# A change to a kernel

A Trainium2 kernel in Tile. Each change is traced through the code before it is run; then its result is given, and at the end why.

## The inputs

From the reference program:

~~~python
D_MODEL = 1024
BATCH = 1
SEQ = 256
DEPTH = 2
CHUNK = 64
Q_BLOCK = 128
HEAD_DIM = 64
FOX_HEADS = 8
FOX_DIM = FOX_HEADS * HEAD_DIM
GLA_HEADS = 4
GLA_DK = 64
GLA_DV = 128
GLA_QK = GLA_HEADS * GLA_DK
GLA_V = GLA_HEADS * GLA_DV
GLA_RANK = 16
GLA_TAU = 16.0
MIX_WIDTH = FOX_DIM + GLA_V
IN_COLS = 3 * FOX_DIM + FOX_HEADS + 2 * GLA_QK + 2 * GLA_V + GLA_RANK
S5_GROUP = 16
S5_GROUPS = D_MODEL // S5_GROUP
S5_STATE = 64
D_FF = 2816
N_EXPERTS = 8
TOP_K = 2
EXPERT_FF = 2816
N_EVEN = (DEPTH + 1) // 2
N_ODD = DEPTH // 2
EPS = 1e-6
N_MIXERS = 2
D_PLE = 256
RMS_EPS = 1e-6
SSD_EXPAND = 2
SSD_D_INNER = SSD_EXPAND * D_MODEL
SSD_HEAD_DIM = 64
SSD_HEADS = SSD_D_INNER // SSD_HEAD_DIM
SSD_GROUPS = 8
SSD_D_STATE = 128
SSD_CONV = 5
SSD_CHUNK = 128
SSD_BC = SSD_GROUPS * SSD_D_STATE
SSD_CONV_DIM = SSD_D_INNER + 4 * SSD_BC
SSD_IN_DIM = SSD_D_INNER + SSD_CONV_DIM + 2 * SSD_HEADS
GRID_W = 64
NA_HEAD_DIM = 64
NA_HEADS = D_MODEL // NA_HEAD_DIM
NA_WIN_ROWS = 8
def setup_inputs(seed=0):
    out = dict(first_inputs(seed))
    for name, value in second_inputs(seed + 1).items():
        if name != "x":
            out[name + "_2"] = value
    return out
def setup_inputs(seed=0):
    import zlib
    import numpy as np
    out = dict(_drawn_inputs(seed))
    spreads = {}
    factors = {'e_gla_b2': 8.0,
     'e_gla_norm': 3.807,
     'o_norm_mix': 6.099,
     'o_mod_mix_b': 3.305,
     'o_lam_re': 64.0,
     'o_log_dt': 2.887,
     'o_b_re': 3.283,
     'o_c_re': 2.778,
     'o_c_im': 3.23,
     'ffn1_norm_2': 4.876,
     'mix_norm_2': 2.843,
     'ffn2_norm_2': 7.508,
     'ple_norm_2': 58.613,
     'ple_post_norm_2': 44.857,
     'ssd_d_2': 64.0,
     'ssd_norm_2': 3.977,
     'na_q_norm_2': 28.363,
     'na_k_norm_2': 28.62,
     'na_rpb_2': 64.0,
     'ssd_conv_b_2': 5.815}
    for name, (base, spread) in spreads.items():
        noise = np.random.default_rng([zlib.crc32(name.encode()), seed]).standard_normal(out[name].shape)
        drawn = base * np.exp(spread * noise) if base else spread * noise
        out[name] = __import__('jax').numpy.asarray(drawn.astype(out[name].dtype))
    for name, factor in factors.items():
        out[name] = (out[name] * factor).astype(out[name].dtype)
    return out
~~~

## The kernel

This version passes the check below. Parts that the changes do not touch are left out, as marked.

~~~python
import math
from contextlib import ExitStack, nullcontext
import numpy as np
import concourse.bacc as bacc
import concourse.bass as bass
import concourse.tile as tile
from concourse import mybir
F32 = mybir.dt.float32
FR = mybir.dt.float32r
I32 = mybir.dt.int32
U8 = mybir.dt.uint8
U32 = mybir.dt.uint32
AF = mybir.ActivationFunctionType
OP = mybir.AluOpType
AX = mybir.AxisListType
T = 256
D = 1024
KD = 8
FF = 2816
SEG = 256
NSEG = FF // SEG
# ... lines 22 to 27 stand in the diff
        ("gla_b2", "e_gla_b2", 2), ("final", "final_norm", 8), ("dskip", "o_d_skip", 8), ("b_omix", "o_mod_mix_b", 24),
        ("b_offn", "o_mod_ffn_b", 24), ("n_f1", "ffn1_norm_2", 16), ("n_mix", "mix_norm_2", 16), ("n_f2", "ffn2_norm_2", 16),
        ("n_ple", "ple_norm_2", 16), ("ple_post", "ple_post_norm_2", 16), ("conv_b", "ssd_conv_b_2", 48),
        ("ssd_norm", "ssd_norm_2", 16), ("conv_w", "ssd_conv_w_2", 240), ("ssd_d", None, 16), ("q_norm", None, 1),
        ("k_norm", None, 1), ("dt_bias", None, 1), ("a_log", None, 1), ("fox_fb", None, 1)]
NVEC = sum(n for _, _, n in VECS)
def lay_out(inp):
    inp = {k: np.asarray(v) for k, v in inp.items()}
    def part(w, k=None):
        return w.reshape(-1, 128, w.shape[-1]).transpose(1, 0, 2)
    def cut(w, ranges):
        return np.stack([part(np.concatenate([w[:, a:b] for a, b in r], 1)) for r in ranges])
    def every(w, width=256):
        return cut(w, [[(a, a + width)] for a in range(0, w.shape[1], width)])
    def tok(w, c0):
        return np.stack([part(w[s * 512:(s + 1) * 512, c0:c0 + 512]) for s in range(2)])
    f = np.float32
    o = {}
    o["x"] = part(inp["x"][0].T)
    special = {"ssd_d": np.repeat(inp["ssd_d_2"][0], 64), "q_norm": np.tile(inp["na_q_norm_2"][0], 2),
               "k_norm": np.tile(inp["na_k_norm_2"][0], 2)}
    for n, key in (("dt_bias", "ssd_dt_bias_2"), ("a_log", "ssd_a_log_2")):
        special[n] = np.concatenate([inp[key].reshape(-1), np.zeros(64, f)])
    fb = special["fox_fb"] = np.zeros(128, f)
    fb[0:8] = fb[32:40] = inp["e_fox_fb"][0]
    o["vecs"] = np.concatenate([(inp[key].reshape(-1) if key else special[n]).reshape(-1, 128).T for n, key, _ in VECS], 1)
# ... lines 54 to 58 left out
    o["e_fv"], o["e_gv"] = tok(w, 1024), tok(w, 2056)
    ws = np.zeros((D, 80), f)
# ... lines 61 to 66 left out
    for n in ("o_exp_gate", "o_exp_up"):
        o[n] = np.stack([every(w) for w in inp[n][0]])
    for n in ("ffn1_w_gu_2", "ffn2_w_gu_2", "ple_w_gate_2"):
        o[n] = np.stack([every(w) for w in inp[n]])
# ... lines 71 to 75 left out
    o["s5_lam"] = np.stack([pair(inp["o_lam_re"][0])[..., 0], pair(inp["o_lam_im"][0])[..., 0],
                            pair(np.repeat(inp["o_log_dt"][0][:, None], 64, 1))[..., 0]], 1)
    o["s5_b"] = np.stack([pair(inp["o_b_re"][0]), pair(inp["o_b_im"][0])], 1)
    o["s5_c"] = np.stack([pair(inp[n][0].transpose(0, 2, 1)) for n in ("o_c_re", "o_c_im")], 1)
    o["ple_p"] = np.stack([part(p[0].T) for p in inp["p_2"]])
# ... lines 81 to 88 left out
    o["na_qkv"] = np.stack([tok(w, c0 + 512 * half) for half in range(2) for c0 in (0, 1024, 2048)])
    dr = np.stack([np.arange(-2, 4), np.arange(-3, 3)]) + 7
    dc = np.clip(np.arange(64)[None, :] - np.arange(64)[:, None] + 15, 0, 30)
    rp = inp["na_rpb_2"][0][:, dr][:, :, :, dc]
    o["na_bias"] = rp.transpose(1, 3, 0, 2, 4).reshape(128, 16, 6, 64)
    return {k: np.ascontiguousarray(v) for k, v in o.items()}
# ... lines 95 to 98 left out
class Stream:
# ... lines 100 to 121 left out
    def _load(self, i):
# ... lines 123 to 139 left out
        off = 0
        for ap in self.plan[i][1]:
            _, k, c = ap.shape
            nc.sync.dma_start(t[:, off:off + k * c].rearrange("p (k c) -> p k c", c=c), ap)
            off += k * c
        assert off <= self.size
        self.raw[i] = (t, off)
    def _views(self, i, tiles):
        out, off = [], 0
        for ap in self.plan[i][1]:
            _, k, c = ap.shape
            out.append(tuple(t[:, off:off + k * c].rearrange("p (k c) -> p k c", c=c) for t in tiles))
            off += k * c
        return out
    def _prep(self, i):
# ... lines 155 to 167 left out
        for c in range(0, n, m):
            cs = slice(c, c + m)
            with self.K.tc.high_priority(offset=SPLIT_ORDER[k0]) if k0 in SPLIT_ORDER else nullcontext():
                nc.scalar.activation(hi[:, cs], t[:, cs], AF.Copy)
                nc.vector.tensor_sub(lo[:, cs], t[:, cs], f32(hi[:, cs]))
# ... lines 173 to 201 left out
class Kernel:
    def __init__(self, tc, A, ctx):
# ... lines 204 to 207 left out
        self.const = self.pool(tc.tile_pool(name="const", bufs=1))
# ... lines 209 to 226 left out
    def split(self, hi, lo, src):
        self.nc.scalar.activation(hi, src, AF.Copy)
        self.nc.vector.tensor_sub(lo, src, f32(hi))
    def stt(self, out, in0, scalar, in1, op0, op1):
        self.nc.vector.scalar_tensor_tensor(out, in0, scalar, in1, op0=op0, op1=op1)
    def setup(self):
        nc, const = self.nc, self.const
        self.x = const.tile([128, KD, T], F32, name="x")
        jp = const.tile([128, 128], I32, name="jp")
        nc.gpsimd.iota(jp, pattern=[[1, 128]], base=0, channel_multiplier=-1)
        self.ident = const.tile([128, 128], F32, name="ident")
        nc.vector.tensor_scalar(self.ident, jp, 0.0, None, op0=OP.is_equal)
        self.ones = const.tile([128, 128], F32, name="ones")
        nc.vector.memset(self.ones, 1.0)
        self.jp = jp
# ... lines 242 to 252 left out
    def silu_row(self):
        nc = self.nc
        self.srow = self.one.tile([128, D], F32, name="srow")
        nc.sync.dma_start(self.srow, self.A["c_row"].to_broadcast([128, D]))
# ... lines 257 to 264 left out
    def mod_plan(self, name, norm, part, pe):
# ... lines 266 to 269 left out
        def bias_of(c, src):
            o = out[:, 2 * c:2 * c + 2]
            bc = bias[:, part * 8 + 2 * c:part * 8 + 2 * c + 2]
            if part == 1:
                self.stt(o, src, 1.0, bc, OP.add, OP.add)
                nc.vector.tensor_mul(o, o, self.v["n_" + norm][:, 2 * c:2 * c + 2])
            else:
                nc.vector.tensor_add(o, src, bc)
        def on_pe(c):
            def fn(raw):
# ... lines 280 to 285 left out
                nc.scalar.activation(acc, b[:, 0:256], AF.Copy)
# ... lines 287 to 320 left out
    def sq_add(self, p, src, ss, gain=None, last=3):
        nc = self.nc
        sq = self.act.tile([128, 2, T], F32, name="sq", bufs=2)
        if gain is None:
            nc.scalar.activation(sq, src, AF.Square)
        else:
            for j in range(2):
                nc.scalar.activation(sq[:, j, :], src[:, j, :], AF.Square, scale=gain[:, j:j + 1])
# ... lines 329 to 338 left out
    def part_split(self, p, g):
        nc = self.nc
        for d in (2 * p, 2 * p + 1):
            nc.scalar.activation(self.hh[:, d, :], self.x[:, d, :], AF.Copy, scale=g[:, d:d + 1])
        for d in (2 * p, 2 * p + 1):
            self.stt(self.hl[:, d, :], self.x[:, d, :], g[:, d:d + 1], f32(self.hh[:, d, :]), OP.mult, OP.subtract)
    def rstd_from(self, v, r):
# ... lines 346 to 349 left out
        if n <= 8:
            nc.gpsimd.tensor_tensor(r, v, self.mhalf.to_broadcast([128, n]), op=OP.pow)
# ... lines 352 to 357 left out
        self.stt(r, m, 1.5, r, OP.add, OP.mult)
    def col_sums(self, out, ss):
        n = len(ss) - 1
        for i, t in enumerate(ss[1:] + ss[:1]):
# ... lines 362 to 387 left out
    def mod_norm(self, norm, row=None, pre=None):
# ... lines 389 to 395 left out
        if pre is not None:
            R = self.act.tile([128, T], F32, name="rstd", bufs=2)
            nc.vector.tensor_copy(R, row)
            for p in range(4):
                t = pre[:, 2 * p:2 * p + 2, :]
                nc.gpsimd.tensor_mul(t, t, R[:, None, :].to_broadcast([128, 2, T]))
                for d in (2 * p, 2 * p + 1):
                    nc.scalar.activation(self.hh[:, d, :], pre[:, d, :], AF.Identity, bias=sh[:, d:d + 1])
                for d in (2 * p, 2 * p + 1):
                    self.stt(self.hl[:, d, :], pre[:, d, :], sh[:, d:d + 1], f32(self.hh[:, d, :]), OP.add, OP.subtract)
            return
        for d in range(KD):
            t = self.one.tile([128, T], F32, name="mn", bufs=2)
            self.stt(t, self.x[:, d, :], a[:, d:d + 1], row, OP.mult, OP.mult)
            nc.scalar.activation(self.hh[:, d, :], t, AF.Identity, bias=sh[:, d:d + 1])
            self.stt(self.hl[:, d, :], t, sh[:, d:d + 1], f32(self.hh[:, d, :]), OP.add, OP.subtract)
    def h(self, k):
        return self.hh[:, k, :], self.hl[:, k, :]
    def proj(self, keys, evac, k_outer=False, K=KD, act=None):
# ... lines 415 to 431 left out
        for i, key in enumerate(keys):
# ... lines 433 to 438 left out
    def proj_tok(self, keys, evac, act=None, per=4, mid=None):
# ... lines 440 to 442 left out
        for s, key in enumerate(keys):
            w = self.W.take(key)
            for a in range(2):
                for k in range(per):
                    kk = s * per + k
                    h = act(kk)
                    hs = (h[0][:, a * 128:(a + 1) * 128], h[1][:, a * 128:(a + 1) * 128])
                    self.mm3(banks[a], hs, (w[0][:, k, :], w[1][:, k, :]), kk == 0, kk == n * per - 1)
# ... lines 451 to 478 left out
    def resid_const(self, p, acc, c):
        xs = self.x[:, 2 * p:2 * p + 2, :]
        self.stt(xs, acc, c, xs, OP.mult, OP.add)
    def resid_add(self, p, acc):
        xs = self.x[:, 2 * p:2 * p + 2, :]
        self.nc.vector.tensor_add(xs, xs, acc)
    def resid_gate(self, p, acc, g):
        for i in range(2):
            d = 2 * p + i
            self.stt(self.x[:, d, :], acc[:, i, :], g[:, d:d + 1], self.x[:, d, :], OP.mult, OP.add)
# ... lines 489 to 502 left out
    def ffn(self, key, tail, fold, end=None, mid=None):
# ... lines 504 to 507 left out
        with self.tc.tile_pool(name="ffn", bufs=1) as pool:
            def evac(s, bs):
                bg, bu = [b.rearrange("p (a t) -> p a t", a=2) for b in bs]
                g = pool.tile([128, 2, T], F32, name="gu", bufs=2)
                if fold:
                    u = pool.tile([128, 2, T], F32, name="up", bufs=2)
                    r = st['r'][:, None, :].to_broadcast([128, 2, T])
# ... lines 515 to 559 left out
    def even_plan(self):
# ... lines 561 to 565 left out
        for i, n in enumerate(("gq", "gk", "fq0", "fq1", "fk0", "fk1")):
# ... lines 567 to 579 left out
    def even_consts(self, pool, tmp):
        nc, A = self.nc, self.A
        E = self.E = {}
        E["fb"] = self.v["fox_fb"][:40, :]
        w2 = pool.tile([80, 256], F32, name="w2")
        nc.gpsimd.dma_start(w2[64:80, :], A["e_gla_w2"])
        E["w2"] = w2
# ... lines 587 to 597 left out
        E["hmf"], E["L"], E["R"] = hmf, L, R
        cm = pool.tile([128, T], F32, name="cmask")
        nc.gpsimd.memset(cm[:, 0:128], 0.0)
        nc.vector.tensor_scalar(cm[:, 128:256], self.jp, 0.0, NEG, op0=OP.is_gt, op1=OP.mult)
        E["cm"] = cm
# ... lines 603 to 605 left out
        E["go"] = go
# ... lines 607 to 614 left out
        for i, sh in enumerate((6, 5, 4, 3, 2, 1, 0)):
# ... lines 616 to 618 left out
            v.tensor_scalar(b, self.jp, 0.0, None, op0=OP.is_gt)
            v.tensor_scalar(a, a, 1.0, None, op0=OP.is_equal)
            v.tensor_tensor(lm[:, i, :], a, b, op=OP.mult)
        v.tensor_scalar(lm[:, 7, :], self.jp, 0.0, None, op0=OP.is_equal)
        E["lm"] = lm
    def log_sigmoid(self, out, x, t, scale):
        nc = self.nc
        self.stt(t, x, -1.0, x, OP.mult, OP.max)
# ... lines 627 to 629 left out
        self.stt(out, t, -scale, out, OP.mult, OP.add)
    def even_mixer(self, pool, tail):
        nc, tc, E = self.nc, self.tc, self.E
# ... lines 633 to 638 left out
        nc.scalar.activation(glr[64:80, :], bs[64:80, :T], AF.Copy)
        lf = pool.tile([40, T], F32, name="lf")
        nc.vector.tensor_scalar(lf, bs[0:40, :T], E["fb"][:, 0:1], None, op0=OP.add)
# ... lines 642 to 653 left out
        self.proj([("e", "gq")], lambda i, b: nc.scalar.activation(gq, v2(b), AF.Copy, scale=0.125))
        self.proj([("e", "gk")], lambda i, b: nc.vector.tensor_copy(gk, v2(b)))
        b = self.bank("acc")
        for a in range(2):
            self.mm(b[:, a * T:(a + 1) * T], E["w2"][64:80, a * 128:(a + 1) * 128], glr[64:80, :], start=a == 0)
# ... lines 659 to 664 left out
        for a in range(2):
            nc.vector.tensor_tensor_scan(bc[:, a, :], E["go"], la[:, a, :], 0.0, op0=OP.mult, op1=OP.add)
        self.log_sigmoid(lf, lf, pool.tile([40, T], F32, name="lft", tag="gG", bufs=2), 1.0)
        cum = pool.tile([40, T], F32, name="cum")
        nc.vector.tensor_tensor_scan(cum, self.ones[:40, 0:1].to_broadcast([40, T]), lf, 0.0, op0=OP.mult, op1=OP.add)
        nc.vector.tensor_copy(E["L"][0:8, :], cum[0:8, :])
        def q_evac(half):
            def f(i, b):
                for j in range(2):
                    for s in range(2):
                        nc.scalar.activation(fqz[s * 64:(s + 1) * 64, 4 * half + 2 * j + s, :], b[s * 64:(s + 1) * 64, j * T:(j + 1) * T],
                                             AF.Copy, scale=0.125)
# ... lines 677 to 683 left out
        def decay(m):
# ... lines 685 to 687 left out
            nc.vector.tensor_sub(gvw, bv, bv[:, :, m - 1:m].to_broadcast([128, T // m, 2 * m]))
            self.stt(G, G, -1.0, G, OP.mult, OP.min)
            nc.scalar.activation(G, G, AF.Exp)
            return G
        def q_heads(dst, G):
            for s in range(2):
                r = slice(s * 64, (s + 1) * 64)
                d = dst[r].rearrange("p (a s) t -> p a s t", s=2)[:, :, s, :]
                if G is None:
                    nc.scalar.activation(d, gq[r], AF.Copy)
# ... lines 698 to 828 left out
        oc = pool.tile([128, 4, T], F32, name="goc", tag="gqz1")
# ... lines 830 to 886 left out
    def poly_trig(self, pool, th, sn, vs):
# ... lines 888 to 896 left out
        for i, c in enumerate((c1, c2, c3)):
            self.stt(y, k, -c, th if i == 0 else y, OP.mult, OP.add)
# ... lines 899 to 902 left out
        for n, sg in ((7, -1), (5, 1), (3, -1)):
            self.stt(p, p, sg / f(n), z, OP.add, OP.mult)
        self.stt(sn, p, 1.0, y, OP.add, OP.mult)
        v.tensor_scalar(p, z, 1.0 / f(10), None, op0=OP.mult)
        for n, sg in ((8, -1), (6, 1), (4, -1), (2, 1)):
            self.stt(p, p, sg / f(n), z, OP.add, OP.mult)
        v.tensor_copy(vs, p)
        for _ in range(2):
            self.stt(p, vs, -1.0, self.one32, OP.mult, OP.add)
            v.tensor_mul(vs, sn, sn)
            v.tensor_scalar(vs, vs, 2.0, None, op0=OP.mult)
            self.stt(sn, sn, 2.0, p, OP.mult, OP.mult)
    def s5_tables(self, pool, rot, tmp):
        nc, A = self.nc, self.A
        v = nc.vector
        S = self.S = {}
# ... lines 919 to 952 left out
        cs, c2, s2 = t("s_cs"), t("s_c2"), t("s_s2")
        v.tensor_scalar(cs, vs, -1.0, 1.0, op0=OP.mult, op1=OP.add)
        v.tensor_mul(x, sn, sn)
        v.tensor_scalar(c2, x, -2.0, 1.0, op0=OP.mult, op1=OP.add)
        self.stt(s2, sn, 2.0, cs, OP.mult, OP.mult)
# ... lines 958 to 962 left out
        def cmul(pr_, pi_, xr, xi, cr, ci, neg=False):
            shape = [128, 8, 4, 16]
            pr_, pi_, xr, xi = [w if len(w.shape) == 4 else w.rearrange("p (d q) k -> p d q k", d=8) for w in (pr_, pi_, xr, xi)]
            cr, ci = [w.rearrange("p (d q) -> p d q", d=8)[:, :, :, None].to_broadcast(shape) for w in (cr, ci)]
            fs = (g.tensor_add, g.tensor_sub) if neg else (g.tensor_sub, g.tensor_add)
            for o, p, q, f in ((pr_, (xr, cr), (xi, ci), fs[0]), (pi_, (xi, cr), (xr, ci), fs[1])):
# ... lines 969 to 980 left out
        nc.scalar.activation(Co[:, 1], Co[:, 1], AF.Copy, scale=-1.0)
        cmul(Co[:, 2], Co[:, 3], Co[:, 0], Co[:, 1], ar, ai, neg=True)
        n = 2
        while n < 128:
# ... lines 985 to 992 left out
            for q0 in range(0, 32, nq):
                qs = slice(q0, q0 + nq)
                cb, sb = cn[:, qs, None].to_broadcast([128, nq, n]), sn_[:, qs, None].to_broadcast([128, nq, n])
                for out, w, z, f in ((C, cb, sb, g.tensor_sub), (N, sb, cb, g.tensor_add)):
# ... lines 997 to 1001 left out
    def s5_mixer(self, pool, tail):
        nc, S = self.nc, self.S
# ... lines 1004 to 1016 left out
        def weights(d):
            qs = slice(4 * d, 4 * d + 4)
            CX = cx[d % 2]
            for s in range(2):
                rs = slice(64 * s, 64 * s + 64)
                act.activation(zz[rs, :, :, :, s, :].rearrange("p i q j k -> p (i q j) k"), S["B"][rs, d].rearrange("p i q j k -> p (i q j) k"), AF.Copy)
                act.activation(zb[rs, :, :, s, :].rearrange("p i q k -> p (i q) k"), S["B"][rs, d, :, :, 1, :].rearrange("p i q k -> p (i q) k"), AF.Copy)
                act.activation(CX[rs, 0:4, :, s, :], S["Co"][rs, :, qs, :], AF.Copy)
                act.activation(CX[rs, 4:6, :, s, :], S["Co"][rs, 0:4:2, qs, :], AF.Copy, scale=-1.0)
# ... lines 1026 to 1030 left out
            act.activation(LT, b.rearrange("p (i s) -> p i s", i=4), AF.Copy)
# ... lines 1032 to 1035 left out
            for r in range(4):
                q = 2 * (r % 2) + r // 2
                rs, ws = slice(32 * r, 32 * r + 32), slice(32 * q, 32 * q + 32)
                act.activation(K0[rs, rs], b[ws, ws], AF.Copy)
            w[d] = LT, CX.rearrange("p i q g k -> p i (q g k)"), K0
        def inputs(d, ub):
            u = pool.tile([128, 2, 128], F32, name="u", bufs=2)
            act.activation(u, eo(ub), AF.Copy)
            us = pool.tile([128, 2, 128], F32, name="us", bufs=2)
            for r in range(4):
                for j in range(2):
                    o = 64 * (r // 2) + 32 * j
                    act.activation(us[o:o + 32, r % 2, :], u[32 * r:32 * r + 32, j, :], AF.Copy)
            st[d], st[d, "s"] = u, us
        def states(d, half):
# ... lines 1051 to 1053 left out
            rs = slice(64 * half, 64 * half + 64)
            for q in range(2):
                for i in range(2):
                    self.mm(bv[:, q, i, :], LT[rs, 2 * i + q, :], st[d, "s"][rs, q, :], q == 0 and i == 0)
            q0 = 4 * d + half
            bc = lambda t: t[:, q0:q0 + 3:2, None, :].to_broadcast([128, 2, 2, 128])
# ... lines 1060 to 1066 left out
            for q in range(2):
                for i in range(2):
                    v.tensor_tensor_scan(x[:, q, i, :], S["rho"][:, q0 + 2 * q:q0 + 2 * q + 1].to_broadcast([128, 128]), t1[:, q, i, :], 0.0,
# ... lines 1070 to 1074 left out
        def outputs(d, half):
# ... lines 1076 to 1081 left out
            for n, (x, i, c) in enumerate(st.pop((d, half))):
                for q in range(2):
                    r = 2 * half + q
                    rs, ws = slice(32 * r, 32 * r + 32), slice(32 * (2 * q + half), 32 * (2 * q + half) + 32)
                    self.mm(y[rs, 1, :], CX[:, c, ws], x[:, q, i, :], False, n == 3)
                    self.mm(y[rs, 0, 1:128], CX[:, c + 2 if c < 2 else 5, ws], x[:, q, i, 0:127], False, n == 3)
# ... lines 1088 to 1092 left out
            self.stt(eo(yd), u, self.v["dskip"][:, d:d + 1], y, OP.mult, OP.add)
            act.activation(t, yd, AF.Square)
            act.activation(t, t, AF.Copy, scale=0.044715, bias=1.0)
# ... lines 1096 to 1138 left out
    def moe_plan(self):
        A = self.A
        def src(name, e, s):
            def f():
                i = bass.ds(self.moe_ids()[e], 1) if e else slice(0, 1)
# ... lines 1144 to 1147 left out
        for e in range(8):
            for s in range(NSEG + 1):
                if s < NSEG:
                    self.W.add(("m", e, 'g', s), src("o_exp_gate", e, s))
                    self.W.add(("m", e, 'u', s), src("o_exp_up", e, s))
                if s:
                    self.W.add(("m", e, 'd', s - 1), src("o_exp_down", e, s - 1))
# ... lines 1155 to 1164 left out
    def moe_route(self, pool, tmp):
# ... lines 1166 to 1200 left out
        for a in range(2):
            v.tensor_scalar(gate[:, a, :], oh[:, a, 0, :], g[:, a, 0:1], None, op0=OP.mult)
            self.stt(gate[:, a, :], oh[:, a, 1, :], g[:, a, 1:2], gate[:, a, :], OP.mult, OP.add)
        tri = tmp.tile([128, 128], F32, name="tri")
        v.tensor_scalar(tri, self.jp, 0.0, None, op0=OP.is_gt)
# ... lines 1206 to 1211 left out
        self.stt(pos, b[:, 0:16].rearrange("p (a e) -> p a e", a=2), 4096.0, asn, OP.add, OP.mult)
# ... lines 1213 to 1216 left out
        v.tensor_scalar(u8, cnt, 128.5, None, op0=OP.is_gt)
        v.memset(u8[:, 0:1], 0.0)
        v.tensor_tensor_scan(no, self.ones[:, 0:1].to_broadcast([128, 8]), u8, 0.0, op0=OP.mult, op1=OP.add)
        self.stt(star, no, 1.0, u8, OP.is_equal, OP.mult)
        self.stt(star[:, 7:8], no[:, 7:8], 0.0, star[:, 7:8], OP.is_equal, OP.add)
        v.tensor_scalar(no, star, -1.0, 1.0, op0=OP.mult, op1=OP.add)
        def turns(x, n, name):
            o, w = pool.tile([128, n, 8], F32, name=name), tmp.tile([128, n, 8], F32, name="w" + name)
            bc = lambda t: t[:, None, :].to_broadcast([128, n, 8])
# ... lines 1226 to 1228 left out
            v.tensor_mul(w[:, :, 0:7], x[:, :, 7:8].to_broadcast([128, n, 7]), bc(star)[:, :, 0:7])
# ... lines 1230 to 1240 left out
        for i, src in enumerate((hh, hl)):
            for a in range(2):
                for half in range(2):
                    b = self.bank("acc")
                    for j in range(4):
                        self.tr(b[:, j * 128:(j + 1) * 128], f32(src[:, 4 * half + j, a * 128:(a + 1) * 128]))
# ... lines 1247 to 1249 left out
                    else:
                        nc.scalar.activation(o, b, AF.Copy)
# ... lines 1252 to 1260 left out
        v.tensor_scalar(ip, self.jp, 31, None, op0=OP.bitwise_and)
# ... lines 1262 to 1268 left out
    def moe_beyond(self, pool):
# ... lines 1270 to 1274 left out
        v.tensor_tensor(ov, cnt, cap, op=OP.is_gt)
        v.tensor_tensor_scan(od, self.ones[:, 0:1].to_broadcast([128, 8]), ov, 0.0, op0=OP.mult, op1=OP.add)
# ... lines 1277 to 1280 left out
        v.tensor_sub(rel, pos, cap[:, None, :].to_broadcast([128, 2, 8]))
        for i in range(3):
            self.stt(w, od, float(i + 1), ov, OP.is_equal, OP.mult)
# ... lines 1284 to 1298 left out
    def moe_select_one(self, pool, P, out, e, which, tag, slot="slot"):
# ... lines 1300 to 1308 left out
        S = pool.tile([128, T], FR, name="mS" + tag, bufs=2 * n)
        nc.scalar.activation(S, b[:, :T], AF.Copy)
# ... lines 1311 to 1328 left out
    def moe_gather_one(self, P, hg, k):
# ... lines 1330 to 1337 left out
        for e in range(ne):
            src = b[:, :2 * n].rearrange("p (i e s) -> p i e s", i=2, e=ne)[:, :, e, :]
            if e:
                nc.vector.tensor_copy(hg[e][:, k], src)
            else:
                nc.scalar.activation(hg[e][:, k], src, AF.Copy)
    def moe_extra(self, pool):
        nc, M = self.nc, self.M
        P, ((S, gs),) = self.moe_select(pool, [(M["pos"][:, :, 7], M["gate"][:, :, 7])], "x", "slotx")
        Sx = pool.tile([128, 2, T], F32, name="mSxc")
        for c in range(2):
            nc.scalar.activation(Sx[:, c, :], f32(S), AF.Copy, scale=M["par"][:, c:c + 1])
# ... lines 1350 to 1356 left out
        nc.scalar.activation(hx, b[:, :256].rearrange("p (k s) -> p k s", k=KD), AF.Copy)
        st = {}
        def gu(i, s):
            def f(raw):
# ... lines 1361 to 1370 left out
                nc.scalar.activation(sx[0:64], b[64:128], AF.Copy)
                nc.vector.tensor_add(sx[0:64], sx[0:64], b[0:64])
                nc.scalar.activation(sy, sx[32:64], AF.Copy)
# ... lines 1374 to 1393 left out
        for s in range(NSEG):
            for i, n in enumerate("gu"):
                self.W.also["m", 7, n, s] = gu(i, s)
            self.W.also["m", 7, 'd', s] = down(s)
        def end():
            yx = pool.tile([128, 512], F32, name="msx", bufs=1)
            nc.scalar.activation(yx, st["y"], AF.Copy, scale=gs[:, 0:1])
            return lambda d: (yx[:, (d % 4) * 128:(d % 4 + 1) * 128], Sx[:, d // 4, :])
        return end
    def moe_block(self, pool, hg, S, gs, take, done, tag, extra=None, between={}):
# ... lines 1404 to 1408 left out
        def gu(s):
            b = self.bank("pj")
            for i, n in enumerate("gu"):
# ... lines 1412 to 1425 left out
        def down(s):
            w = take('d', s)
            mh, ml = m.pop(s)
            for j in range(2):
                for c in range(2):
                    cs = slice(c * 512, (c + 1) * 512)
                    self.mm3(y[c], (mh[:, j, :], ml[:, j, :]), (w[0][:, j, cs], w[1][:, j, cs]), s == 0 and j == 0, s == NSEG - 1 and j == 1)
# ... lines 1433 to 1442 left out
        for c in range(2):
            nc.scalar.activation(yh[:, c, :], y[c], AF.Copy, scale=gs[:, 0:1])
            self.stt(yl[:, c, :], y[c], gs[:, 0:1], f32(yh[:, c, :]), OP.mult, OP.subtract)
        g = self.mod["offn", 2]
        ex = extra() if extra else None
        def back(p):
            b = self.bank("acc")
            for i in range(2):
                d = 2 * p + i
                for part, yy in enumerate((yh, yl)):
# ... lines 1453 to 1457 left out
    def moe(self, pool):
# ... lines 1459 to 1461 left out
        def prep(q):
# ... lines 1463 to 1469 left out
            def gather(k):
                if not k:
                    sel.update(zip(es, out))
                    st["hg"] = self.moe_slots(pool, 2, "")
                    hgs.update(zip(es, st["hg"]))
# ... lines 1475 to 1479 left out
        for e in range(8):
            if e == 1:
                self.moe_beyond(M["pool"])
            parts = {s: [f] for s, f in enumerate(back)}
            if e % 2 == 1 and e + 1 < 8:
                for s, f in enumerate(prep(e // 2 + 1)):
# ... lines 1486 to 1519 left out
    def final_fold(self):
# ... lines 1521 to 1540 left out
        def end():
# ... lines 1542 to 1560 left out
            def later():
                for d in range(KD):
                    self.stt(self.x[:, d, :], self.x[:, d, :], gf[:, d:d + 1], R1, OP.mult, OP.mult)
            return r2, R, later
        return end
    def ssd_plan(self):
        A, W = self.A, self.W
        W.add(("ssd", "dt"), A["ssd_dt"])
        for g in range(8):
            for i, n in enumerate("xfbz"):
                W.add(("ssd", n, g), A["ssd_cols"][4 * g + i])
        self.down_plan(("ssd", "o"), A["ssd_w_out_2"][0], 16)
    def ssd_consts(self, pool):
# ... lines 1574 to 1581 stand in the diff
        na = S["na"] = pool.tile([64, 32], F32, name="sna")[:, 0:1]
        nc.scalar.activation(na, self.v["a_log"][:64, :], AF.Exp)
        nc.vector.tensor_scalar(na, na, -1.0, None, op0=OP.mult)
        S["cz"] = {}
        for n, k in (("x", 2), ("f", 1), ("b", 1)):
            for i in range(k):
                z = S["cz"][n, i] = pool.tile([128, 2, T + 4], F32, name=f"cz{n}{i}")
                nc.gpsimd.memset(z[:, :, 0:2], 0.0)
                nc.gpsimd.memset(z[:, :, T + 2:T + 4], 0.0)
    def ssd_dt(self, pool, b, r):
        nc, S = self.nc, self.S
# ... lines 1593 to 1597 left out
        self.stt(e, x, -1.0, x, OP.mult, OP.max)
# ... lines 1599 to 1604 left out
        for n in (15, 13, 11, 9, 7, 5, 3):
            self.stt(p, p, 2.0 / n, s2, OP.add, OP.mult)
        self.stt(p, p, 2.0, s, OP.add, OP.mult)
        dt = e
        self.stt(dt, x, 0.0, p, OP.max, OP.add)
        dta, cum = s, x
        v.tensor_scalar(dta, dt, S["na"], None, op0=OP.mult)
        v.tensor_tensor_scan(cum[0:32, :], S["go"][0:32, :], dta[0:32, :], 0.0, op0=OP.mult, op1=OP.add)
        v.tensor_tensor_scan(cum[32:64, ::-1], S["go"][32:64, :], dta[32:64, ::-1], 0.0, op0=OP.mult, op1=OP.add)
        S["dram"] = self.dram.tile([64, T], F32, name="cumd")
        nc.gpsimd.dma_start(S["dram"], cum)
        v.tensor_scalar(dt, dt, 1e-37, None, op0=OP.max)
        nc.scalar.activation(dt, dt, AF.Ln)
# ... lines 1618 to 1649 stand in the diff
        nc, S = self.nc, self.S
        v = nc.vector
        v2 = lambda b: b.rearrange("p (a t) -> p a t", a=2)
        ssy = self.sums("ssb")
        yh, yl = pool.tile([128, 16, T], FR, name="yh"), pool.tile([128, 16, T], FR, name="yl")
        st, D_ = {}, {}
        conv_t = {"x": lambda g: (2 * g, 2 * g + 1), "f": lambda g: (16 + g, 24 + g), "b": lambda g: (32 + g, 40 + g)}
        def conv(n, g, b):
            z = S["cz"][n, g % 2 if n == "x" else 0]
            v.tensor_mul(z[:, :, 2:T + 2], v2(b), st["r"][:, None, :].to_broadcast([128, 2, T]))
            c = pool.tile([128, 2, T], F32, name="cv" + n, bufs=2)
            cw, cb = self.v["conv_w"], self.v["conv_b"]
            tl = conv_t[n](g)
            for j in range(2):
                nc.scalar.activation(c[:, j, :], z[:, j, 0:T], AF.Identity, scale=cw[:, tl[j]:tl[j] + 1], bias=cb[:, tl[j]:tl[j] + 1])
# ... lines 1665 to 1676 stand in the diff
        def gate(g, b):
            z = pool.tile([128, 2, T], F32, name="sz", bufs=2)
            v.tensor_mul(z, v2(b), st["r"][:, None, :].to_broadcast([128, 2, T]))
            nc.scalar.activation(z, z, AF.Silu)
            D_["z", g] = z
        def scan(g, tag="acc"):
            E = D_.pop(("E", g))
            xs, fb, bb, sz = [D_.pop((n, g)) for n in "xfbz"]
            b = self.bank(tag)
            for c in range(2):
                for j in range(2):
                    self.tr(b[:, c * 256 + j * 128:c * 256 + (j + 1) * 128], xs[:, j, c * 128:(c + 1) * 128])
            xd = pool.tile([128, 2, 4, 64], F32, name="xd", bufs=2)
            with self.tc.high_priority(offset=100):
                nc.scalar.activation(xd, b.rearrange("p (c h e) -> p c h e", c=2, h=4), AF.Copy)
            for r, bc in enumerate((fb, bb)):
                b = self.bank(tag)
# ... lines 1694 to 1703 stand in the diff
            yb = self.bank(tag)
            jobs = ((0, 0, 0, 256, 0), (0, 1, 128, 256, 2), (1, 1, 0, 256, 1), (1, 0, 0, 128, 0))
            for n, (r, c, t0, t1, i) in enumerate(jobs):
                for h in range(4):
                    o = yb[64 * (h % 2):64 * (h % 2) + 64, (h // 2) * T:(h // 2 + 1) * T]
                    self.mm(o[:, t0:t1], xd[:, c, h, :], E[r][:, h].rearrange("p i t -> p (i t)")[:, i * 128:i * 128 + t1 - t0],
                            n == 0 and h < 2, n == 3)
# ... lines 1711 to 1717 stand in the diff
                nc.scalar.activation(yh[:, d, :], sz[:, j, :], AF.Copy, scale=gn[:, d:d + 1])
                self.stt(yl[:, d, :], sz[:, j, :], gn[:, d:d + 1], f32(yh[:, d, :]), OP.mult, OP.subtract)
            self.sq_add(g, sz, ssy, last=7)
        w0, w1 = self.W.take(("ssd", "dt")), self.W.take(("ssd", "x", 0))
        b0, b1 = self.bank("pj"), self.bank("pj")
        for k in range(KD):
            self.mm3(b0[:64, :T], (w0[0][:, k, :], w0[1][:, k, :]), self.h(k), k == 0, k == KD - 1)
            for j in range(2):
                js = slice(j * 128, (j + 1) * 128)
                self.mm3(b1[:, j * T:(j + 1) * T], (w1[0][:, k, js], w1[1][:, k, js]), self.h(k), j == 0 and k == 0, k == KD - 1)
        st["r"] = self.norm_end()[1]
        self.W.done(("ssd", "dt"), ("ssd", "x", 0))
        self.ssd_dt(pool, b0, st["r"])
        conv("x", 0, b1)
        for g in range(8):
            for n in "xfb":
                if (n, g) != ("x", 0):
# ... lines 1735 to 1744 stand in the diff
            v.tensor_mul(t, acc, row["r"][:, None, :].to_broadcast([128, 2, T]))
            xs = self.x[:, 2 * p:2 * p + 2, :]
            v.tensor_add(xs, xs, t)
            tail(p)
        dn = self.Down(self, ("ssd", "o"), 16, t2)
        scan(7, "pj")
        scan_out(7, "pj")
# ... lines 1752 to 1755 left out
    def na_plan(self):
        A, W = self.A, self.W
        for half in range(2):
            for i, n in enumerate("qkv"):
# ... lines 1760 to 1762 left out
    def na_consts(self, pool, tmp):
# ... lines 1764 to 1777 left out
        v.tensor_scalar(m, d, 0.0, NEG, op0=OP.is_lt, op1=OP.mult)
        v.tensor_scalar(u, d, 15.0, NEG, op0=OP.is_gt, op1=OP.mult)
        v.tensor_add(m, m, u)
        def bias(quarter):
            hs = slice(4 * quarter, 4 * quarter + 4)
            nc.gpsimd.dma_start(bt[:, hs], A["na_bias"][:, hs])
            for h in range(4 * quarter, 4 * quarter + 4):
                nc.gpsimd.tensor_add(bt[:, h], bt[:, h], m[:, None, :].to_broadcast([128, 6, 64]))
# ... lines 1786 to 1788 left out
    def na(self, pool, tail):
# ... lines 1790 to 1800 left out
        def qk(half, i):
            def f(a, b):
                t = raw[half, i, a] = pool.tile([128, 512], F32, name="nqk", bufs=4)
                sq = pool.tile([128, 512], F32, name="nsq", bufs=1)
                nc.scalar.activation(t, b, AF.Copy, scale=rc["r"][:, a:a + 1])
# ... lines 1806 to 1811 left out
        def vproj(half):
            def f(a, b):
                nc.scalar.activation(vt[half][:, a, :], b, AF.Copy, scale=rc["r"][:, a:a + 1])
            self.proj_tok(keys("v", half), f)
        def qk_norm(half):
# ... lines 1817 to 1820 left out
            for i in range(2):
                for a in range(2):
                    t = raw.pop((half, i, a))
                    rr = r[:, (2 * i + a) * 8:(2 * i + a + 1) * 8][:, :, None].to_broadcast([128, 8, 64])
# ... lines 1825 to 1829 left out
                    ts = slice(a * 128, (a + 1) * 128)
                    bv = b.rearrange("p (j t) -> p j t", j=4)
                    if i == 0:
                        for s in range(2):
                            rs = slice(64 * s, 64 * s + 64)
                            o = qz[half][rs].rearrange("p (j s) t -> p j s t", s=2)[:, :, s, ts]
                            nc.scalar.activation(o, bv[rs], AF.Copy, scale=N["qg"][rs, :])
# ... lines 1837 to 1853 left out
        def pv(h, P, ob, tag):
# ... lines 1855 to 1860 left out
            if h % 2:
                nc.scalar.activation(pt, b.rearrange("p (s t) -> p s t", s=2), AF.Copy)
# ... lines 1863 to 1869 left out
        def quarter(qd, tags, between=()):
# ... lines 1871 to 1889 left out
            v.tensor_mul(o, ob.rearrange("p (a h e) -> p a h e", a=2, h=4), ri[:, :, :, None].to_broadcast([128, 2, 4, 64]))
# ... lines 1891 to 1930 left out
    def embed(self, i, pool, name):
# ... lines 1932 to 1936 left out
        for p in range(4):
            b = self.bank("pj")
            for j in range(2):
                d = 2 * p + j
                for k in range(2):
                    ds = slice(d * 128, (d + 1) * 128)
                    self.mm3(b[:, j * T:(j + 1) * T], (w[0][:, k, ds], w[1][:, k, ds]), (ph[:, k, :], pl[:, k, :]), j == 0 and k == 0, k == 1)
            nc.scalar.activation(t[:, 2 * p:2 * p + 2, :], b.rearrange("p (a t) -> p a t", a=2), AF.Copy)
        nc.gpsimd.dma_start(o, t)
        self.W.done(("pp", i))
    def embed_norm(self, i, pool):
# ... lines 1948 to 1955 left out
        for d in range(KD):
            self.stt(pp[:, d, :], pp[:, d, :], post[:, d:d + 1], r, OP.mult, OP.mult)
        return pp
    def ple(self, i, pool, pp, hs, tail):
        nc = self.nc
        st = {}
        act = lambda k: (hs[0][:, k, :], hs[1][:, k, :])
        def evac(p, b):
# ... lines 1964 to 1966 left out
            nc.vector.tensor_mul(t, b.rearrange("p (a t) -> p a t", a=2), st["r"][:, None, :].to_broadcast([128, 2, T]))
            nc.scalar.activation(t, t, AF.Sigmoid)
            nc.vector.tensor_mul(t, t, pp[:, 2 * p:2 * p + 2, :])
            xs = self.x[:, 2 * p:2 * p + 2, :]
            nc.vector.tensor_add(xs, xs, t)
# ... lines 1972 to 1976 left out
    def build(self, out, units):
# ... lines 1978 to 1983 left out
        nxt = dict(zip(units, units[1:] + ["out"]))
        gains = {"f1": "n_f1", "ssd": "n_mix", "na": "n_mix", "f2": "n_f2", "ple": "n_ple"}
        mods = {"even": "emix", "effn": "effn", "s5": "omix", "moe": "offn"}
        def prep(u, p):
# ... lines 1988 to 1990 left out
            if u in mods:
# ... lines 1992 to 1994 left out
                if u == "moe" and u != first:
                    if p == 0:
                        self.xa = self.s5p.tile([128, KD, T], F32, name="yg")
                    for d in (2 * p, 2 * p + 1):
                        nc.scalar.activation(self.xa[:, d, :], self.x[:, d, :], AF.Copy, scale=self.mod["offn", 1][:, d:d + 1])
# ... lines 2000 to 2081 left out
        for n, u in enumerate(units):
# ... lines 2083 to 2094 left out
            elif u == "effn":
# ... lines 2096 to 2101 left out
                with tc.tile_pool(name="s5t", bufs=1) as st:
# ... lines 2103 to 2105 left out
            elif u == "s5":
                if u == first:
                    self.s5c = es.enter_context(tc.tile_pool(name="s5c", bufs=1))
                    self.s5r = rx.enter_context(tc.tile_pool(name="s5r", bufs=1, side="right"))
                    with tc.tile_pool(name="s5t", bufs=1) as st:
# ... lines 2111 to 2174 left out
def kernel(**inputs):
# ... lines 2176 to 2186 left out
    got = np.asarray(r.results[0]["out_0_dram"])
    return np.ascontiguousarray(got.transpose(1, 0, 2).reshape(D, T).T)[None]
~~~

## The check

Each version is built for the chip and then run in the instruction-level simulator with its race detector on. The run must end, and the outputs must be finite and agree with the reference within bounds. A version can fail by a data race, a semaphore race, a deadlock, NaN or inf, wrong values, a read of memory that it has not written, or a refusal by the build. The simulator fills memory that was never written with NaN and refuses most reads of bytes that still belong to an earlier tile. Tile gives a tile its slot at its first write; tiles of one tag take their slots in the order in which the code first writes them, while other ready work may be reordered; a deadlock over slots is found when the kernel is built.

## Change 1, to the kernel above

~~~diff
--- before.py
+++ after.py
@@ -22,6 +22,7 @@
 MID = 3
 EPS = 1e-6
 NEG = -1e30
+FMAX = float(np.finfo(np.float32).max)
 SPLIT_ORDER = {"s": -30, "f1_0": -100, "e": -200, "f2_0": 50}
 VECS = [("c", "c", 8), ("n_emix", "e_norm_mix", 8), ("b_emix", "e_mod_mix_b", 24), ("n_effn", "e_norm_ffn", 8),
         ("b_effn", "e_mod_ffn_b", 24), ("n_omix", "o_norm_mix", 8), ("n_offn", "o_norm_ffn", 8), ("gla_norm", "e_gla_norm", 1),
@@ -1574,8 +1575,8 @@
         nc = self.nc
         S = self.S = {}
         S["mask"] = [pool.tile([128, 128], F32, name=f"smask{i}") for i in range(2)]
-        for m, op in zip(S["mask"], (OP.is_lt, OP.is_gt)):
-            nc.vector.tensor_scalar(m, self.jp, 0.0, NEG, op0=op, op1=OP.mult)
+        for m, op in zip(S["mask"], (OP.is_ge, OP.is_le)):
+            nc.vector.tensor_scalar(m, self.jp, 0.0, None, op0=op)
         go = S["go"] = pool.tile([64, T], F32, name="sgo")
         nc.gpsimd.memset(go, 1.0)
         nc.gpsimd.memset(go.rearrange("p (c i) -> p c i", i=128)[:, :, 0:1], 0.0)
@@ -1618,32 +1619,25 @@
         off = s2[:, 0:128]
         for o, c, l in ((0, 0, 127), (32, 1, 128)):
             rs, cs = slice(o, o + 32), slice(c * 128, (c + 1) * 128)
-            self.stt(off[rs], dt[rs, cs], cum[rs, l:l + 1], cum[rs, cs], OP.add, OP.subtract)
+            self.stt(off[rs], cum[rs, cs], cum[rs, l:l + 1], dt[rs, cs], OP.subtract, OP.subtract)
         v.tensor_sub(p, cum, dt)
         b = self.bank("ms")
-        for i, src in enumerate((p[:, 0:128], p[:, 128:256], off)):
+        for i, src in enumerate((p[:, 0:128], off, p[:, 128:256])):
             self.tr(b[:, 64 * i:64 * (i + 1)], src)
         tok = S["tok"] = pool.tile([128, 3, 2, 32], F32, name="stok")
         v.tensor_copy(tok, b[:, :192].rearrange("p (i r h) -> p i r h", i=3, r=2))
     def ssd_decay(self, pool, g):
         nc, S = self.nc, self.S
-        cr = pool.tile([128, 2, 4, T], F32, name="crow", bufs=1)
         src = S["dram"].rearrange("(r h) t -> r h t", r=2)[:, 4 * g:4 * g + 4, :]
-        for r in range(2):
-            nc.sync.dma_start(cr[:, r], src[r][None].to_broadcast([128, 4, T]))
         out = []
         for r in range(2):
-            E = pool.tile([128, 4, 3, 128], F32, name="E", bufs=3)
-            hs = slice(4 * g, 4 * g + 4)
-            for c in range(2):
-                d = E[:, :, 2 * c, :]
-                cc = S["tok"][:, c, r, hs][:, :, None].to_broadcast([128, 4, 128])
-                nc.gpsimd.tensor_sub(d, cr[:, r, :, c * 128:(c + 1) * 128], cc)
-                nc.gpsimd.tensor_add(d, d, S["mask"][r][:, None, :].to_broadcast([128, 4, 128]))
-            oc = S["tok"][:, 2, r, hs][:, :, None].to_broadcast([128, 4, 128])
-            t = slice(128, 256) if r == 0 else slice(0, 128)
-            nc.gpsimd.tensor_add(E[:, :, 1, :], cr[:, r, :, t], oc)
+            E = pool.tile([128, 4, 3, 128], F32, name="E", bufs=4)
+            for i, n, t in ((0, 2, 0), (2, 1, 128)) if r == 0 else ((0, 1, 0), (1, 2, 0)):
+                nc.sync.dma_start(E[:, :, i:i + n, :].rearrange("p h i t -> p h (i t)"), src[r][None, :, t:t + n * 128].to_broadcast([128, 4, n * 128]))
             out.append(E)
+        for r, E in enumerate(out):
+            cc = S["tok"][:, :, r, 4 * g:4 * g + 4].rearrange("p i h -> p h i")
+            nc.vector.tensor_sub(E, E, cc[:, :, :, None].to_broadcast([128, 4, 3, 128]))
             nc.scalar.activation(E, E, AF.Exp)
         return out
     def ssd(self, pool, tail):
@@ -1665,12 +1659,7 @@
             for k in range(1, 5):
                 for j in range(2):
                     w = cw[:, 48 * k + tl[j]:48 * k + tl[j] + 1]
-                    if n == "x" and j:
-                        t = pool.tile([128, T], F32, name="cvt", bufs=1)
-                        nc.gpsimd.tensor_mul(t, z[:, j, k:k + T], w.to_broadcast([128, T]))
-                        nc.gpsimd.tensor_add(c[:, j], c[:, j], t)
-                    else:
-                        self.stt(c[:, j, :], z[:, j, k:k + T], w, c[:, j, :], OP.mult, OP.add)
+                    self.stt(c[:, j, :], z[:, j, k:k + T], w, c[:, j, :], OP.mult, OP.add)
             with self.tc.high_priority(offset=-100) if n == "x" else nullcontext():
                 nc.scalar.activation(c, c, AF.Silu)
             D_[n, g] = c
@@ -1694,10 +1683,13 @@
                 c0, c1 = slice(0, 128), slice(128, 256)
                 for i, (s, t) in enumerate(((c0, c0), (c0, c1) if r == 0 else (c1, c0), (c1, c1))):
                     self.mm(b[:, i * 128:(i + 1) * 128], bc[:, 0, s], bc[:, 1, t], i == 0, i == 2)
-                cb = b[:, None, 0:384].to_broadcast([128, 4, 384])
+                cb = pool.tile([128, 3, 128], F32, name="scb", bufs=2)
+                b = b[:, 0:384].rearrange("p (i t) -> p i t", i=3)
                 e = E[r].rearrange("p h i t -> p h (i t)")
                 with self.tc.high_priority(offset=100):
-                    v.tensor_mul(e, e, cb)
+                    v.tensor_mul(cb[:, 0::2], b[:, 0::2], S["mask"][r][:, None, :].to_broadcast([128, 2, 128]))
+                    nc.scalar.activation(cb[:, 1], b[:, 1], AF.Copy)
+                    self.stt(e, e, FMAX, cb.rearrange("p i t -> p (i t)")[:, None, :].to_broadcast([128, 4, 384]), OP.min, OP.mult)
             D_["s", g] = E, xs, xd, sz
         def scan_out(g, tag="acc"):
             E, xs, xd, sz = D_.pop(("s", g))
@@ -1711,7 +1703,7 @@
             for j in range(2):
                 d = 2 * g + j
                 self.stt(xs[:, j, :], xs[:, j, :], self.v["ssd_d"][:, d:d + 1], yb[:, j * T:(j + 1) * T], OP.mult, OP.add)
-            nc.gpsimd.tensor_mul(sz, sz, xs)
+            v.tensor_mul(sz, sz, xs)
             gn = self.v["ssd_norm"]
             for j in range(2):
                 d = 2 * g + j
@@ -1735,10 +1727,11 @@
                     self.proj([("ssd", n, g)], lambda i, b: conv(n, g, b))
                 if n == "f" and g:
                     scan(g - 1)
+                if n == "x":
+                    D_["E", g] = self.ssd_decay(pool, g)
             self.proj([("ssd", "z", g)], lambda i, b: gate(g, b))
             if g:
                 scan_out(g - 1)
-            D_["E", g] = self.ssd_decay(pool, g)
         row = {}
         def t2(p, acc):
             t = pool.tile([128, 2, T], F32, name="ot", tag="xd", bufs=2)
~~~

### Trace

1. The diff, in order.
 - `FMAX` is a new module float, the fp32 maximum.
 - `ssd_consts`: the two `smask` tiles become 0/1 (`is_ge`, `is_le`) instead of 0/`NEG`.
 - `ssd_dt`: `off` has its sign reversed; the transposes into bank "ms" go in the order chunk 0, `off`, chunk 1, so `stok` changes layout.
 - `ssd_decay`: `crow` goes, `E` has `bufs=4`, sync DMAs fill `E` directly, and one vector subtract and one Exp follow.
 - `conv`: tag `cvt` and its gpsimd pair go.
 - `scan`: new tag `scb`, masking on the PSUM product, an `stt` with min and mult.
 - `scan_out`: `sz` product moves from gpsimd to vector.
 - Driver loop: `ssd_decay(g)` moves from the end of trip g to `n == "x"`.

2. Mask sense. `jp` comes from `iota(... pattern=[[1, 128]], base=0, channel_multiplier=-1)`, so `jp[p,j] = j - p`. The product in `scan` is `self.mm(b[...], bc[:, 0, s], bc[:, 1, t], ...)`, which gives rows s and columns t. The old r=0 mask put `NEG` where t < s; the new one is 1 where t >= s. The old r=1 mask put `NEG` where t > s; the new one is 1 where t <= s. The diagonal is kept in both. The `None` second operand has the form of `nc.vector.tensor_scalar(self.ident, jp, 0.0, None, op0=OP.is_equal)`. Both are complements.

3. Sign of `off`. Before: `dt + cum[l] - cum`, added to the row. Now: `(cum - cum[l]) - dt`, subtracted from the row. With row c_t the result is c_t - cum_s + cum_l + ln dt_s both times. For r=0 the source is chunk 0 and l=127; for r=1 the source is chunk 1 and l=128. Both columns of `cum` are written by the two scans. `dt` has already been through `nc.scalar.activation(dt, dt, AF.Ln)`. The operands all start on partition 0 or on partition 32, so the two SBUF inputs share a quadrant, as the Trainium skill's VectorE page asks. Equal up to rounding.

4. `stok` index. The transposes of [64,128] sources fill columns 0:64, 64:128 and 128:192; `tok` is read as `(i r h)` with i=3, r=2, h=32. So i=0 is chunk 0, i=1 is `off`, i=2 is chunk 1. `cc = S["tok"][:, :, r, 4 * g:4 * g + 4].rearrange("p i h -> p h i")` has shape [128,4,3], matching `E` [128,4,3,128]. At g=0 the heads are 0:4, at g=3 they are 12:16, at g=7 they are 28:32, all inside 32. The broadcast operand has three free dimensions, the same count as in `to_broadcast([128, 2, 4, 64])` of the `na` quarter.

5. Does the DMA fill all of `E`, with the right times?
 - r=0: (0,2,0) writes i=0,1 from t 0:256; (2,1,128) writes i=2 from t 128:256. So i=0 is t 0:128, i=1 is t 128:256, i=2 is t 128:256.
 - r=1: (0,1,0) writes i=0 from t 0:128; (1,2,0) writes i=1,2 from t 0:256.
 The jobs in `scan_out` read (0,0,0,256,0): i=0,1 for t 0:256; (0,1,128,256,2): i=2; (1,1,0,256,1): i=1,2; (1,0,0,128,0): i=0. All agree. Destination and source both have shape [128, 4, n*128]; i and t merge because i steps 128. No element of `E` is left as NaN. The source tile is written by `nc.gpsimd.dma_start(S["dram"], cum)` before the first call, and Tile orders the sync reads after that DMA's completion.

6. Slots of `E`. Trip 0: `n == "x"` calls `ssd_decay(0)`, two tiles; `scan` is not called. Trip 1: `ssd_decay(1)` takes two more, total four; then `n == "f"` runs `scan(0)`, and after `z` comes `scan_out(0)`, the last reader of `E(0)`. Trip 2: `ssd_decay(2)` needs the slots of `E(0)`, whose last reader is earlier in the code. Trip 7: `ssd_decay(7)` takes the slots of `E(5)`, freed by `scan_out(5)` in trip 6. `scan(7, "pj")` pops `("E", 7)` after the loop. Could the sync queue lock, since weights share it? A stalled `E(g)` DMA waits only for `scan_out(g-2)`, whose weights were taken before `x` of trip g. The wait points backwards each time, so no cycle; three slots would not have sufficed to hold both tiles of `E(0)` and both of `E(1)` at once, four do.

7. Space. `E` is 4*3*128*4 = 6144 bytes; one more buffer adds 6144. `scb` is 1536 bytes twice, 3072. Removed: `crow` 2*4*256*4 = 8192, `cvt` 1024. Added 9216, removed 9216: the sum of these tags in this pool is unchanged.

8. Overflow. The additive mask is gone before Exp, so for t < s at r=0 the exponent is cum_t - cum_s + ln dt_s, with `cum` falling through the chunk; it can be large and positive. Does inf reach a product with zero? `self.stt(e, e, FMAX, cb..., OP.min, OP.mult)` takes the min first: inf becomes the finite maximum, and then times 0 gives 0. `cb` is zero at those places by `v.tensor_mul(cb[:, 0::2], b[:, 0::2], S["mask"][r]...)`. The unmasked i=1 block has the exponent c_t + cum_l - cum_s + ln dt with both decay terms nonpositive, so it stays bounded. Nothing reads `E` between Exp and the min. The inf can live in `E` only as an intermediate; whether the run objects to an intermediate inf is not settled by printed lines, though the check asks for finite outputs.

9. The masking instructions. `b[:, 0:384].rearrange("p (i t) -> p i t", i=3)` is a PSUM view written in full by the three matmuls. `0::2` picks i=0 and 2; the ScalarE Copy fills i=1, so all of `scb` is written before the `stt`. The vector multiply has one PSUM input, within the Trainium skill's PSUM page limit of one. Vector and Scalar read the same bank; the page lists that pair as a collision if unordered, but Tile serialises same-bank accesses by two engines within a tensor. The final `stt` reads SBUF only. `e` and the broadcast are both [128,4,384]. `b` is rebound after the last matmul and again by `self.bank(tag)` on the next r. Two `scb` buffers for r=0,1 are freed by each `stt`.

10. Remaining hunks. In `conv`, the j=1 taps for "x" now run `stt` with the same `w` [128,1] used for j=0; accumulation starts from the Identity activation. In `scan_out`, `v.tensor_mul(sz, sz, xs)` has two SBUF inputs from partition 0, and `yl` and `sq_add` read it later under Tile's tracking. Both are legal moves off gpsimd.

11. Weighing. Algebra, slots, space and operands agree. The riskiest new access is the unmasked Exp result in `E`, closed by `self.stt(e, e, FMAX, ...)` with min before mult. The residual doubt is a complaint about an intermediate inf, ahead of slot order on the sync queue. The forecast is a pass.

Verdict before the run: it passes the check (chance of passing: 80 in 100).

### Result

The version produced NaN or inf.

~~~text
NonfiniteError: dt.float32@E_21925_set:[[1536, 128], [1, 1536]]_acted has 6023 nonfinite elements, 3.063456217447917%
~~~

## Trying a fix

Step 8 described this overflow and left its effect open. `E_21925_set` is `E`, 128 by 1536 (4*3*128); `acted` fits the Exp. Its 6023 nonfinite elements are 3.06 per cent of 196608. The `FMAX` min comes too late; the repair must bound the exponent before Exp, in `ssd_decay`.

~~~diff
--- before.py
+++ after.py
@@ -1639,4 +1639,5 @@
             cc = S["tok"][:, :, r, 4 * g:4 * g + 4].rearrange("p i h -> p h i")
             nc.vector.tensor_sub(E, E, cc[:, :, :, None].to_broadcast([128, 4, 3, 128]))
+            nc.vector.tensor_scalar(E, E, 80.0, None, op0=OP.min)
             nc.scalar.activation(E, E, AF.Exp)
         return out
~~~

With the exponent at most 80, Exp stays near 5.5e34, finite in fp32. Kept entries have nonpositive decay plus ln dt, far below 80, so their values do not change; masked ones still meet a zero in `cb`. The min with `FMAX` becomes harmless. No tile or slot is added. The new vector instruction shifts the schedule, and a second fault may have been hidden, but a pass is likely. Chance of passing: 85 in 100.

The patched version passed the check.

The run confirms that bounding the exponent cures the overflow, and the change stays whole; the patched version was not run on a chip. The clamp also covers the i=1 block, whose decay terms are nonpositive, so the i=0 and i=2 blocks alone would need it. In `scan`, the min with `FMAX` now changes nothing, and a plain multiply could replace the `stt`.

## Why change 1 failed

The rule is the check's: NaN or inf fails, intermediate results included, as the message shows. Before the change, `NEG` was added ahead of Exp, so masked entries became 0. The message gives no positions; the masked halves are the likely ones. By the code's arithmetic a chip would not be harmed, since the min and the zero product give 0; that was not run. So the patch removes an intermediate inf that the check refuses, and not a wrong output.

The trace in hindsight. Step 8 reached the overflow and then let it go: "whether the run objects to an intermediate inf is not settled by printed lines, though the check asks for finite outputs". The check's text also lists "NaN or inf" as a failure by itself, without limiting it to outputs. Step 11 ranked this as a residual doubt and forecast a pass, calling the access closed by `self.stt(e, e, FMAX, ...)`. Reading the order of the lines was enough to see the risk: nothing bounded the argument between the subtract and `AF.Exp`, and `FMAX` itself shows that inf was expected. The patched version puts the bound there.

Step 6's aside that three slots "would not have sufficed" was asserted without being traced. Step 10's "the same `w`" is wrong as worded: `w` is indexed by `tl[j]`, so j=1 has its own column; the failure does not turn on it. The counts in step 7 (9216 bytes added and removed) and the mask and index work of steps 2 to 5 hold on recount.

To carry over. When a change replaces an additive mask before Exp by a multiplicative one after it, bound the Exp argument at the masked places too if it can overflow there: a clamp after Exp keeps the final value finite but comes after inf has been written.
